# A change to a kernel

A Trainium2 kernel in raw Bass. Each change is traced through the code before it is run; then its result is given, and at the end why.

## The inputs

From the reference program:

~~~python
D_MODEL = 1024
BATCH = 1
SEQ = 256
DEPTH = 1
CONV_DIM = 512
CONV_WIDTH = 31
CONV_GROUPS = 8
N_HEADS = 8
HEAD_DIM = 64
ATTN_DIM = N_HEADS * HEAD_DIM
Q_BLOCK = 128
N_EXPERTS = 64
TOP_K = 8
N_GROUPS = 8
TOPK_GROUPS = 4
EXPERT_DIM = 256
SHARED_DIM = 256
ROUTED_SCALE = 2.5
TOKEN_CHUNK_MAX = 1024
EPS = 1e-6
OFF_CONV = 0
OFF_Q = OFF_CONV + 2 * CONV_DIM
OFF_K = OFF_Q + ATTN_DIM
OFF_V = OFF_K + ATTN_DIM
OFF_F = OFF_V + ATTN_DIM
OFF_GC = OFF_F + N_HEADS
OFF_GA = OFF_GC + D_MODEL
IN_COLS = OFF_GA + D_MODEL
kernel_name = "hybrid_conformer_fox_moe_block"
_drawn_inputs = setup_inputs
def setup_inputs(seed: int = 0) -> dict:
    key = jax.random.key(seed)
    ks = jax.random.split(key, 24)
    L, D = DEPTH, D_MODEL
    f32 = jnp.float32
    def nrm(k, shape, scale):
        return jax.random.normal(k, shape, f32) * scale
    return {
        "x": nrm(ks[0], (BATCH, SEQ, D), 1.0),
        "c": nrm(ks[1], (BATCH, D), 1.0),
        "w_ada": nrm(ks[2], (L, D, 6 * D), 0.1 * D ** -0.5),
        "b_ada": nrm(ks[3], (L, 6 * D), 0.02),
        "norm1_g": 1.0 + nrm(ks[4], (L, D), 0.02),
        "w_in": nrm(ks[5], (L, D, IN_COLS), D ** -0.5),
        "w_dw": nrm(ks[6], (L, CONV_WIDTH, CONV_DIM), CONV_WIDTH ** -0.5),
        "b_dw": nrm(ks[7], (L, CONV_DIM), 0.02),
        "conv_gn_g": 1.0 + nrm(ks[8], (L, CONV_DIM), 0.02),
        "conv_gn_b": nrm(ks[9], (L, CONV_DIM), 0.02),
        "w_conv_out": nrm(ks[10], (L, CONV_DIM, D), CONV_DIM ** -0.5),
        "q_norm_g": 1.0 + nrm(ks[11], (L, HEAD_DIM), 0.02),
        "k_norm_g": 1.0 + nrm(ks[12], (L, HEAD_DIM), 0.02),
        "b_forget": 2.0 + nrm(ks[13], (L, N_HEADS), 0.1),
        "w_attn_out": nrm(ks[14], (L, ATTN_DIM, D), ATTN_DIM ** -0.5),
        "w_out": nrm(ks[15], (L, D, D), D ** -0.5),
        "norm2_g": 1.0 + nrm(ks[16], (L, D), 0.02),
        "w_router": nrm(ks[17], (L, D, N_EXPERTS), D ** -0.5),
        "router_bias": nrm(ks[18], (L, N_EXPERTS), 0.01),
        "w_experts_gate_up": nrm(ks[19], (L, N_EXPERTS, D, 2 * EXPERT_DIM), D ** -0.5),
        "w_experts_down": nrm(ks[20], (L, N_EXPERTS, EXPERT_DIM, D), EXPERT_DIM ** -0.5),
        "w_shared_gate_up": nrm(ks[21], (L, D, 2 * SHARED_DIM), D ** -0.5),
        "w_shared_down": nrm(ks[22], (L, SHARED_DIM, D), SHARED_DIM ** -0.5),
    }
def setup_inputs(seed=0):
    import zlib
    import numpy as np
    out = dict(_drawn_inputs(seed))
    spreads = {}
    factors = {'b_ada': 3.036,
     'norm1_g': 8.0,
     'w_dw': 2.863,
     'b_dw': 8.0,
     'conv_gn_g': 8.0,
     'conv_gn_b': 8.0,
     'q_norm_g': 8.0,
     'k_norm_g': 8.0,
     'b_forget': 8.0,
     'w_attn_out': 3.801,
     'norm2_g': 8.0,
     'router_bias': 6.606}
    for name, (base, spread) in spreads.items():
        noise = np.random.default_rng([zlib.crc32(name.encode()), seed]).standard_normal(out[name].shape)
        drawn = base * np.exp(spread * noise) if base else spread * noise
        out[name] = __import__('jax').numpy.asarray(drawn.astype(out[name].dtype))
    for name, factor in factors.items():
        out[name] = (out[name] * factor).astype(out[name].dtype)
    return out
~~~

## The kernel

This version passes the check below. Parts that the changes do not touch are left out, as marked.

~~~python
import concourse.bass as bass
from concourse import mybir
from contextlib import ExitStack
def hybrid_conformer_fox_moe_block(
    nc, x, c, w_ada, b_ada, norm1_g, w_in, w_dw, b_dw, conv_gn_g, conv_gn_b, w_conv_out, q_norm_g,
    k_norm_g, b_forget, w_attn_out, w_out, norm2_g, w_router, router_bias, w_experts_gate_up,
    w_experts_down, w_shared_gate_up, w_shared_down, out,
):
    fp32, fp32r, i32, bf16 = mybir.dt.float32, mybir.dt.float32r, mybir.dt.int32, mybir.dt.bfloat16
    ALU = mybir.AluOpType
    ACT = mybir.ActivationFunctionType
    AX = mybir.AxisListType.X
    PART = 128
    SEQ, D = x.shape[1], x.shape[2]
    TH = SEQ // PART
    KD = D // PART
    TAPS, CONV = w_dw.shape[1], w_dw.shape[2]
    KC = CONV // PART
    HEADS, HD = b_forget.shape[1], q_norm_g.shape[1]
    E, F = w_experts_gate_up.shape[1], w_experts_down.shape[2]
    KF = F // PART
    ATT = HEADS * HD
    OFF_Q = 2 * CONV
    OFF_F = OFF_Q + 3 * ATT
    OFF_G = OFF_F + HEADS
    GROUPS, EPG, TOPG, TOPK = 8, 8, 4, 8
    ROUTED_SCALE = 2.5
    EPS = 1e-6
    W = 512
    SLOTS = SEQ * TOPK
    PADDED = SLOTS + PART
    NW = 4
    CAND = 2 * E
    T_START, T_EXP = 2, 2 + CAND
    GU, DN = KD * 2 * F, KF * D
    SLOTW = GU + DN
    NBUF = 5
    BUFW = KD * W
    NEG = -1.0e30
    LOWEST = -87.0
    WHOLE = 8388608.0
    ctx = ExitStack()
    with ctx:
        def sb(name, shape, dt=fp32):
            return ctx.enter_context(nc.sbuf_tensor(name, shape, dt))
        def sem(name):
            return ctx.enter_context(nc.semaphore(name))
        with nc.sbuf_tensor("ring", [PART, 4 * SLOTW], fp32) as ring:
            pass
        with nc.sbuf_tensor("first_weights", [PART, (NW - 1) * SLOTW], fp32) as first_weights:
            with nc.sbuf_tensor("split", [PART, SLOTW], fp32r) as split:
                pass
        raw = sb("raw", [PART, NW * SLOTW])
        with ExitStack() as early:
            def sbe(name, shape, dt=fp32):
                return early.enter_context(nc.sbuf_tensor(name, shape, dt))
# ... lines 57 to 60 left out
            headsum = sbe("headsum", [PART, 8, 32])
            headrow = sbe("headrow", [PART, 8, PART])
            wf = sbe("wf", [PART, KD, 32])
            fsel = sbe("fsel", [PART, HEADS])
# ... lines 65 to 80 left out
        SI = sb("SI", [PART, TH, PART])
        ST = sb("ST", [PART, SEQ], fp32r)
# ... lines 83 to 90 left out
        def view(t, at, n, k=None):
            v = t[:, at:at + n]
            return v if k is None else v.rearrange("p (k n) -> p k n", k=k)
        TAIL = NBUF * BUFW
        IN_SPLIT = TAIL - (NW - 1) * SLOTW
# ... lines 96 to 107 left out
        convrow = work[0:TAPS + 3, 0:CONV]
        qkrow = work[0:2, 512:640]
        crow = work[0:KD, 640:768]
        h1 = view(ring, TAIL + 2 * D, 2 * D, TH)
        vecrow = work[0:3 * KD, 768:896]
        sc_pad = view(work, 9344, KD * 32, KD)
        mod_row = view(work, 7296, 4 * W, 4)
        gate1, shift2 = view(ring, TAIL, D), view(ring, TAIL + D, D)
        h2 = view(ring, TAIL + 2 * D, 2 * D, TH)
        G2, n2g = view(ring, TAIL + 3 * D, D), view(work, D, D)
        bada = view(iota, 0, 1536, 3)
        adac = view(ring, TAIL + 2 * D, 2 * W, 2)
        AU = view(misc, 0, 1024, KC)
        BU = view(misc, 1024, 1024, KC)
        zf = work[0:HEADS, 9344:9600]
        za = work[0:HEADS, 9600:9856]
        zl = work[0:HEADS, 9856:10112]
        cum = small[0:HEADS, 0:256]
        b_shift, b_scale, g1col, shift1, G1, modt = (small[:, 256 + KD * i:256 + KD * (i + 1)] for i in range(6))
        rs16 = sg[:, :]
        fpart = view(work, 10112, SEQ)
        cdif = view(work, 10368, 1024, KC)
        prob = view(work, 12416, 768, 2)
        probT = view(work, 13184, 768, 2)
        h2T = view(work, 10368, 2048, KD)
        sq2 = view(work, 0, 2 * D, TH)
        shT = hT[:, 0:4, :].rearrange("p (m k) n -> p m (k n)", m=2)
        shg = hT[:, 4:8, :].rearrange("p (m k) n -> p m (k n)", m=2)
        r = {n: work[:, 3072 + 128 * i:3200 + 128 * i].rearrange("p (t e) -> p t e", t=TH)
             for i, n in enumerate(("z", "s", "b", "e", "m", "rep", "sel"))}
        rbias = work[:, 4096:4096 + E]
        top2 = work[:, 4160:4288].rearrange("p (t g e) -> p t g e", t=TH, g=GROUPS)
        gs = work[:, 4288:4304].rearrange("p (t g) -> p t g", t=TH)
        gtop = work[:, 4304:4320].rearrange("p (t g) -> p t g", t=TH)
        grep = work[:, 4320:4336].rearrange("p (t g) -> p t g", t=TH)
        top8 = work[:, 4336:4352].rearrange("p (t e) -> p t e", t=TH)
        gout = work[:, 4352:4368].rearrange("p (t g) -> p t g", t=TH)
        cnt = work[:, 4608:4672]
        incl = work[:, 4672:4736]
        first = work[:, 4736:4800]
        ecnt = work[:, 4930:4931]
        ecum = st2[0:E, 10:11]
        eend = st2[0:E, 12:13]
        slotT = ST[0:E, :]
        counts = work[:, 5200:5328]
        keyrow = work[:, 5328:5456]
        above = work[:, 5456:5584]
        perm = work[:, 5584:5712]
        left, keycol, rank, startv = (work[:, 5712 + i:5713 + i] for i in range(4))
        tcol = work[:, 5720:5723]
        many = work[0:1, 5724:5727]
        nb, na, other = (work[0:1, 5728 + i:5729 + i] for i in range(3))
        Emat = split[0:E, IN_SPLIT:IN_SPLIT + SLOTS]
        h2r = [y2[:, :, :],
               split[:, IN_SPLIT + 2 * D:].rearrange("p (t d) -> p t d", t=TH)]
        SS = split[:, 0:IN_SPLIT].rearrange("p (b t s) -> p b t s", b=2, t=TH)
        hs = work[:, :].rearrange("p (k s) -> p k s", k=KD)
        act = sg
        bank = [ctx.enter_context(nc.psum_tensor(f"bank{i}", [PART, W], fp32)) for i in range(8)]
        acc = bank[4:8]
        psU, psY, psM = bank[0], bank[1:3], bank[3]
        def cols(w, n):
            return w[0, :, n:n + W].rearrange("(k p) n -> p k n", p=PART)
        in_cols = [CONV, 0, OFF_Q, OFF_Q + ATT, OFF_Q + 2 * ATT] + [OFF_G + W * j for j in range(4)]
        order = [("mod", 0), ("mod", 1), ("mod", 2), ("mod", 3), ("in", 0), ("ada", 0), ("in", 1), ("ada", 1), ("ada", 2),
                 ("in", 2), ("ada", 3), ("in", 3), ("ada", 4), ("ada", 5), ("in", 4), ("ada", 6), ("ada", 7),
                 ("in", 5), ("in", 6), ("in", 7), ("in", 8)]
        column = {"mod": [W * j for j in (2, 0, 3, 1)], "ada": [W * (4 + j) for j in range(8)], "in": in_cols}
        pieces = [cols(w_in if kind == "in" else w_ada, column[kind][j]) for kind, j in order]
        pieces += [w_attn_out[0].rearrange("(k p) n -> p k n", p=PART),
                   w_conv_out[0].rearrange("(k p) n -> p k n", p=PART)]
        pieces += [cols(w_out, 0), cols(w_out, W), w_shared_gate_up[0].rearrange("(p k) n -> p k n", p=PART),
                   w_shared_down[0].rearrange("(k p) n -> p k n", p=PART)]
        (AOUT, COUT, WOUT, SHGU, SHD) = (21, 22, 23, 25, 26)
        MOD = [order.index(("mod", j)) for j in range(4)]
        ADA2 = [order.index(("ada", j)) for j in range(8)]
        UNIT_PIECE = [order.index(("in", u // 2)) for u in range(18)]
        def used_by():
            done = {"mod": lambda j: (mod_rows, j + 1), "in": lambda j: (unit_done, 2 * j + 2),
                    "ada": lambda j: (adac_ready, j + 1)}
            users = [done[kind](j) for kind, j in order]
            return users + [(ya_done, 4), (yc_done, 4), (mo_done, 3), (mo_done, 4), (sgu_done, 2), (shared_done, 1)]
        def piece(n):
            k, m = pieces[n].shape[1:]
            return view(ring, (n % NBUF) * BUFW, k * m, k)
        def w_gu(b):
            return view(raw, b * SLOTW, GU, KD)
        def w_dn(b):
            return view(raw, b * SLOTW + GU, DN, KF)
        piece_in = [sem(f"piece_in{i}") for i in range(NBUF)]
        gu_in = [sem(f"gu_in{i}") for i in range(NW)]
        dn_in = [sem(f"dn_in{i}") for i in range(NW)]
        x_in, row_in, vec_in, n2_in, bada_in, wf_in, bf_in, rw_in, rb_in, out_done = map(sem, (
            "x_in", "row_in", "vec_in", "n2_in", "bada_in", "wf_in", "bf_in", "rw_in", "rb_in", "out_done"))
        upad_zero, gates_ready, wf_zero, fpart_done, fpart_out = map(sem, (
            "upad_zero", "gates_ready", "wf_zero", "fpart_done", "fpart_out"))
        cst, pool_chain, sel_ready, aug_zero, iota_ready, pad_ready = map(sem, (
            "cst", "pool_chain", "sel_ready", "aug_zero", "iota_ready", "pad_ready"))
        dve_chain, act_chain = sem("dve_chain"), sem("act_chain")
        rowsT, rows_out, sc_ready, adac_ready, adac_pool, ada_scaled, cT_in, c_in = map(sem, (
            "rowsT", "rows_out", "sc_ready", "adac_ready", "adac_pool", "ada_scaled", "cT_in", "c_in"))
        ada_done, ada2_out = map(sem, ("ada_done", "ada2_out"))
        scpad_ready, mod_rows, mod_rows_out, mod_cols, mod_ready = map(sem, (
            "scpad_ready", "mod_rows", "mod_rows_out", "mod_cols", "mod_ready"))
        h1T_act, h1T_dve = map(sem, ("h1T_act", "h1T_dve"))
        ss_ready, sqrt_in, sqrt_out, h1_ready, h1T_ps = map(sem, (
            "ss_ready", "sqrt_in", "sqrt_out", "h1_ready", "h1T_ps"))
        unit_done, unit_out_dve, unit_out_act, f_done = map(sem, (
            "unit_done", "unit_out_dve", "unit_out_act", "f_done"))
        qkstat, qkrstd, qkb_done, qk_ready = map(sem, (
            "qkstat", "qkrstd", "qkb_done", "qk_ready"))
        gsig_ready, u_ready, conv_step, f_step = map(sem, ("gsig_ready", "u_ready", "conv_step", "f_step"))
        zf_ready, lf_ready, aug_ready = map(sem, ("zf_ready", "lf_ready", "aug_ready"))
        s_done, max_done, exp_done, p_ready, pT_done, pT_out, o_done, o_out = map(sem, (
            "s_done", "max_done", "exp_done", "p_ready", "pT_done", "pT_out", "o_done", "o_out"))
        mean_done, dmu_ready, csq_ready, var_done, crstd, cb_done, yn_ready, cT_ready = map(sem, (
            "mean_done", "dmu_ready", "csq_ready", "var_done", "crstd", "cb_done", "yn_ready", "cT_ready"))
        yc_done, yc_out, ya_done, ya_out, merged, mo_done, x1_ready = map(sem, (
            "yc_done", "yc_out", "ya_done", "ya_out", "merged", "mo_done", "x1_ready"))
        h2_ready, h2T_ps, h2T_ready, logit_done, sgu_done, shg_ready, shT_ready = map(sem, (
            "h2_ready", "h2T_ps", "h2T_ready", "logit_done", "sgu_done", "shg_ready", "shT_ready"))
        cnt_done, left_ready, tcol_ready, tally_ps, tally_in, tally_ready = map(sem, (
            "cnt_done", "left_ready", "tcol_ready", "tally_ps", "tally_in", "tally_ready"))
        z_ready, ez_ready, sel_out, rank_done, ecol_out, ecum_done, tabs_ps_in, tabs_ps, slotT_ps, slotT_out = map(sem, (
            "z_ready", "ez_ready", "sel_out", "rank_done", "ecol_out", "ecum_done", "tabs_ps_in", "tabs_ps",
            "slotT_ps", "slotT_out"))
        E_ready, m1_done, SS_ready, gather_ps, gather_out_act, gather_out_dve, tabs_ready = map(sem, (
            "E_ready", "m1_done", "SS_ready", "gather_ps", "gather_out_act", "gather_out_dve", "tabs_ready"))
        big_gu, trio_gu, big_dn, trio_dn, h2r_hi, h2r_lo = map(sem, (
            "big_gu", "trio_gu", "big_dn", "trio_dn", "h2r_hi", "h2r_lo"))
        hT_ready, silu_done, act_ready, t_done, aT_ready, si_ready, sit_done, st_ready = map(sem, (
            "hT_ready", "silu_done", "act_ready", "t_done", "aT_ready", "si_ready", "sit_done", "st_ready"))
        y_hi, y_lo, shared_done, all_done, fin_gated, fin_dve, fin_pool = map(sem, (
            "y_hi", "y_lo", "shared_done", "all_done", "fin_gated", "fin_dve", "fin_pool"))
        BIG, MID, SMALL = 1, 2, (0, 3)
        TRIO_COLS = [(MID, 0), (MID, 32), (SMALL[0], 64), (SMALL[1], 96)]
        TRIO_WINDOWS = [(MID, 0, 64), (SMALL[0], 64, 32), (SMALL[1], 96, 32)]
        def trio_rank(s, g, n_big, n_trio):
            return n_big + g if s == MID else n_big + n_trio + 2 * g + SMALL.index(s)
        def loop_counts(engine):
            n_trio = engine.value_load(tab[0:1, 0:1], min_val=2, max_val=19)
            n_big = engine.value_load(tab[0:1, 1:2], min_val=3, max_val=E - 1)
            return n_trio, n_big
        def window_of(engine, j):
            return engine.value_load(tab[0:1, bass.ds(j + T_START, 1)], min_val=0, max_val=SLOTS)
        def expert_of(engine, j):
            return engine.value_load(tab[0:1, bass.ds(j + T_EXP, 1)], min_val=0, max_val=E - 1)
        MOD_B = [1, 2, 3, 4]
        H1T_B = [5, 6, 7, 0]
        UNIT_B = [1, 2, 3, 4]
        UNITS = ["g", "g", "a", "a", "q", "q", "k", "k", "v", "v"] + ["m"] * 8
        S_B, PT_B, O_B, M_B = [0, 1, 3, 5], 2, 4, [6, 7]
        MEAN_B = [6, 5]
        ADA2_B = [7, 0, 7, 0, 7, 0, 7, 5]
        block = ctx.enter_context(nc.Block())
        @block.sync
        def _(sp):
            sp.dma_start(crow, c[0].rearrange("(k p) -> k p", p=PART)).then_inc(c_in, 16)
            sp.dma_start(bada[0:PART:32, :, :], b_ada[0].rearrange("(q k n) -> q k n", q=4, k=3)).then_inc(bada_in, 16)
            sp.dma_start(xs[:, :, :], x[0].rearrange("(t p) d -> p t d", p=PART)).then_inc(x_in, 16)
            users = used_by()
            for n in range(len(pieces)):
                if n >= NBUF:
                    sp.wait_ge(*users[n - NBUF])
                    sp.wait_ge(piece_in[n % NBUF], 16 * (n // NBUF))
                sp.dma_start(piece(n), pieces[n]).then_inc(piece_in[n % NBUF], 16)
            def load_gu(b, e):
                sp.dma_start(w_gu(b), w_experts_gate_up[0, bass.ds(e, 1), :, :].rearrange(
                    "o (p k) n -> p (o k) n", p=PART)).then_inc(gu_in[b], 16)
            def load_dn(b, e):
                sp.dma_start(w_dn(b), w_experts_down[0, bass.ds(e, 1), :, :].rearrange(
                    "o (p k) n -> p (o k) n", p=PART)).then_inc(dn_in[b], 16)
            sp.wait_ge(*users[COUT])
            sp.wait_ge(*users[WOUT])
            sp.wait_ge(*users[WOUT + 1])
            sp.wait_ge(tabs_ready, 1)
            e = expert_of(sp, 0)
            load_gu(BIG, e)
            load_dn(BIG, e)
            sp.wait_ge(tally_ready, 1)
            n_trio, n_big = loop_counts(sp)
# ... lines 289 to 297 left out
            def load_big(g):
                e = expert_of(sp, g)
                sp.wait_ge(big_gu, g)
                load_gu(BIG, e)
                sp.wait_ge(big_dn, g)
                load_dn(BIG, e)
# ... lines 304 to 321 left out
        def _(pool):
            chain = [0]
            def link(ins):
                chain[0] += 1
                ins.then_inc(pool_chain, 1)
                pool.wait_ge(pool_chain, chain[0])
# ... lines 328 to 332 left out
            link(pool.memset(headsum[:, :, :], 0.0))
            link(pool.memset(headrow[:, :, :], 0.0))
            for half in range(2):
                hr = headrow[:, :, half * HD:(half + 1) * HD].rearrange("p (a b) c -> p a b c", a=2)
                link(pool.affine_select(out=headsum[half * HD:(half + 1) * HD, :, :],
                                        in_=headsum[half * HD:(half + 1) * HD, :, :],
# ... lines 339 to 357 left out
            link(pool.iota(pcol[:, :], pattern=[[0, 1]], base=0, channel_multiplier=1,
                           allow_small_or_imprecise_dtypes=True))
            link(pool.tensor_scalar(expc[:, :], pcol[:, :], float(E), float(E), ALU.is_ge, ALU.mult))
            link(pool.tensor_scalar(offc[:, :], expc[:, :], float(PART // E), None, ALU.mult))
# ... lines 362 to 378 left out
            pool.iota(iota[:, :], pattern=[[1, PADDED]], base=0, channel_multiplier=0,
                      allow_small_or_imprecise_dtypes=True).then_inc(iota_ready, 1)
            pool.wait_ge(iota_ready, 1)
            pool.wait_ge(left_ready, 1)
# ... lines 383 to 401 left out
        def _(a):
            chain = [0]
            def link(ins):
                chain[0] += 1
                ins.then_inc(act_chain, 1)
                a.wait_ge(act_chain, chain[0])
# ... lines 408 to 426 left out
            for i in (0, 2):
                a.wait_ge(h1T_ps, i + 1)
                a.wait_ge(mod_ready, i + 2)
                for kk in range(2):
                    k = 2 * i + kk
                    a.activation(h1T[:, k, :], bank[H1T_B[i]][:, kk * SEQ:(kk + 1) * SEQ], ACT.Identity,
                                 scale=G1[:, k:k + 1], bias=shift1[:, k:k + 1]).then_inc(h1T_act, 1)
            def ada_out(j):
                dst = (gate1, shift2, G2, gate2[:, :])[j // 2][:, (j % 2) * W:(j % 2) * W + W]
                a.wait_ge(ada_done, j + 1)
                a.activation(dst, bank[ADA2_B[j]][:, :], ACT.Identity if j // 2 == 2 else ACT.Copy,
                             bias=1.0 if j // 2 == 2 else 0.0).then_inc(ada2_out, 1)
            for u, kind in enumerate(UNITS[:10]):
# ... lines 440 to 443 left out
                a.wait_ge(unit_done, u + 1)
                ps = bank[UNIT_B[u % 4]]
                ps2 = ps[:, :].rearrange("p (k n) -> p k n", k=2)
                if kind == "g":
# ... lines 448 to 461 left out
                if u == 7:
# ... lines 463 to 469 left out
                    a.wait_ge(qkstat, 2)
                    a.activation(rs16[:, :], rs16[:, :], ACT.Sqrt).then_inc(qkrstd, 1)
            def gate_out(h):
                a.wait_ge(unit_done, 10 + h + 1)
                a.activation(gates[:, 2 * h:2 * h + 2, :], bank[M_B[h % 2]][:, :].rearrange("p (k n) -> p k n", k=2),
                             ACT.Copy).then_inc(unit_out_act, 1)
            def head_exp(h):
                a.wait_ge(max_done, 2 * h + 2)
                if h >= 2:
                    a.wait_ge(pT_done, h - 1)
                ps, o = bank[S_B[h % 4]], 6 if h % 2 == 0 else 10
                a.activation(prob[:, h % 2, 0:PART], ps[:, 0:PART], ACT.Exp, bias=st2[:, o:o + 1],
                             accum_out=st2[:, o + 2:o + 3])
                a.activation(prob[:, h % 2, PART:3 * PART], ps[:, PART:3 * PART], ACT.Exp, bias=st2[:, o + 1:o + 2],
                             accum_out=st2[:, o + 3:o + 4]).then_inc(exp_done, 1)
# ... lines 485 to 501 left out
            a.wait_ge(crstd, 1)
            a.activation(rs16[:, :], rs16[:, :], ACT.Sqrt).then_inc(crstd, 1)
            for k in range(KC):
                a.wait_ge(yn_ready, k // 2 + 1)
                a.activation(cacc[:, k, :], sqb[:, k, :], ACT.Silu, scale=convc[:, k, TAPS + 1:TAPS + 2],
                             bias=convc[:, k, TAPS + 2:TAPS + 3]).then_inc(cT_ready, 1)
            def exp_z(t):
                a.wait_ge(z_ready, t + 1)
                a.activation(r["e"][:, t], r["z"][:, t], ACT.Exp, scale=-1.0).then_inc(ez_ready, 1)
            def h2_hi(t):
                a.wait_ge(h2_ready, 2 * t + 2)
                a.activation(h2r[0][:, t, :], h2[:, t, :], ACT.Copy).then_inc(h2r_hi, 1)
# ... lines 514 to 542 left out
            def big_input(g):
                p = window_of(a, g)
                a.activation(hT[:, :, :], hs[:, :, bass.ds(p, PART)], ACT.Copy).then_inc(hT_ready, 1)
            def trio_input(g):
                for s, c, n in TRIO_WINDOWS:
                    p = window_of(a, trio_rank(s, g, n_big, n_trio))
                    ins = a.activation(hT[:, :, c:c + n], hs[:, :, bass.ds(p, n)], ACT.Copy)
                ins.then_inc(hT_ready, 1)
            def gate():
                a.activation(sg[:, :].rearrange("s (k f) -> s f k", k=KF), psU[:, 0:F].rearrange("s (f k) -> s f k", k=KF),
                             ACT.Silu).then_inc(silu_done, 1)
            def turned(i):
                a.wait_ge(t_done, i + 1)
                a.activation(aT[:, :, :], psM[:, 0:F].rearrange("p (k n) -> p k n", k=KF), ACT.Copy).then_inc(aT_ready, 1)
            def outputs(i, down, count):
                a.wait_ge(down, count)
                a.wait_ge(st_ready, i + 2)
                for n in range(2):
                    a.activation(y2[:, 0, n * W:(n + 1) * W], psY[n][:, :], ACT.Copy, scale=wcol[:, 0:1]).then_inc(y_hi, 1)
# ... lines 562 to 580 left out
        def _(v):
            chain = [0]
            def link(ins):
                chain[0] += 1
                ins.then_inc(dve_chain, 1)
                v.wait_ge(dve_chain, chain[0])
            def rstd(t=0, n=TH):
                v.tensor_scalar(st2[:, 2 + t:2 + t + n], st2[:, t:t + n], 1.0 / D, EPS, ALU.mult, ALU.add).then_inc(sqrt_in, 1)
            def rstd2(done, t=0, n=TH):
                ms, root, r0, e, r1 = (st2[:, c + t:c + t + n] for c in (2, 4, 6, 8, 14))
                v.wait_ge(sqrt_out, done)
                link(v.reciprocal(r0, root))
                link(v.tensor_tensor(e, r0, r0, ALU.mult))
                link(v.tensor_tensor(e, e, ms, ALU.mult))
                link(v.tensor_scalar(e, e, -0.5, 1.5, ALU.mult, ALU.add))
                link(v.tensor_tensor(r1, r0, e, ALU.mult))
# ... lines 597 to 624 left out
            def mod_row_out(j):
                v.wait_ge(mod_rows, j + 1)
                v.tensor_copy(mod_row[:, j, :], bank[MOD_B[j]][:, :]).then_inc(mod_rows_out, 1)
            def mod_column(j):
                ks = slice(4 * (j // 2), 4 * (j // 2) + 4)
                b = bank[MOD_B[j]]
                v.wait_ge(mod_cols, j + 1)
                if j % 2 == 0:
                    link(v.tensor_tensor(modt[:, ks], b[:, 0:4], g1col[:, ks], ALU.mult))
                    v.tensor_tensor(G1[:, ks], modt[:, ks], b_scale[:, ks], ALU.add).then_inc(mod_ready, 1)
                else:
                    v.tensor_tensor(shift1[:, ks], b[:, 0:4], b_shift[:, ks], ALU.add).then_inc(mod_ready, 1)
            def h1_out(i):
                v.wait_ge(mod_ready, i + 1)
                v.wait_ge(h1T_ps, i + 1)
                for kk in range(2):
                    k = 2 * i + kk
                    v.tensor_scalar(h1T[:, k, :], bank[H1T_B[i]][:, kk * SEQ:(kk + 1) * SEQ], G1[:, k:k + 1],
                                    shift1[:, k:k + 1], ALU.mult, ALU.add).then_inc(h1T_dve, 1)
            mod_row_out(0)
# ... lines 645 to 656 left out
            def gated(u):
                v.wait_ge(unit_done, u + 1)
                v.wait_ge(unit_out_act, u - 1)
                k = 2 * (u - 2)
                v.tensor_tensor(upad[:, k:k + 2, TAPS - 1:TAPS - 1 + SEQ],
                                bank[UNIT_B[u % 4]][:, :].rearrange("p (k n) -> p k n", k=2),
                                gsig[:, k:k + 2, :], ALU.mult).then_inc(unit_out_dve, 1)
            gated(2)
# ... lines 665 to 672 left out
            def taps(n):
                first, last = taps_done[0], min(taps_done[0] + n, TAPS)
                taps_done[0] = last
                if first == last:
                    return
                with v.Fori(first, last) as j:
                    for k in range(KC):
                        v.wait_ge(conv_step, (j - 1) * KC + k + 1)
                        v.scalar_tensor_tensor(cacc[:, k, :], upad[:, k, bass.ds(j, SEQ)], convc[:, k, bass.ds(j, 1)],
                                               cacc[:, k, :], ALU.mult, ALU.add).then_inc(conv_step, 1)
# ... lines 683 to 689 left out
            v.wait_ge(qkstat, 1)
            v.tensor_scalar(rs16[:, :], bank[6][:, 0:SEQ], EPS, None, ALU.add).then_inc(qkstat, 1)
            ada_sum(11)
            v.wait_ge(qkrstd, 1)
            v.reciprocal(rs16[:, :], rs16[:, :]).then_inc(qkrstd, 1)
            v.wait_ge(lf_ready, 1)
            link(v.tensor_scalar(za, zf, 0.0, None, ALU.min))
# ... lines 697 to 705 left out
            for i in range(4):
                v.wait_ge(qkb_done, i + 1)
                v.scalar_tensor_tensor(qk[:, 2 * i:2 * i + 2, :], qk[:, 2 * i:2 * i + 2, :],
                                       qkg[:, i // 2:i // 2 + 1],
                                       bank[UNIT_B[i % 4]][:, :].rearrange("p (k n) -> p k n", k=2),
                                       ALU.mult, ALU.mult).then_inc(qk_ready, 1)
            def head_max(h):
                ps = bank[S_B[h % 4]]
                v.wait_ge(s_done, h + 1)
                o = 6 if h % 2 == 0 else 10
                v.tensor_reduce(st2[:, o:o + 1], ps[:, 0:PART], AX, ALU.max, negate=True).then_inc(max_done, 1)
                v.tensor_reduce(st2[:, o + 1:o + 2], ps[:, PART:3 * PART], AX, ALU.max, negate=True).then_inc(max_done, 1)
            def head_norm(h):
                o = 8 if h % 2 == 0 else 12
                v.wait_ge(exp_done, h + 1)
                link(v.reciprocal(st2[:, o:o + 2], st2[:, o:o + 2]))
                v.tensor_scalar(prob[:, h % 2, 0:PART], prob[:, h % 2, 0:PART], st2[:, o:o + 1], None, ALU.mult)
                v.tensor_scalar(prob[:, h % 2, PART:3 * PART], prob[:, h % 2, PART:3 * PART], st2[:, o + 1:o + 2],
                                None, ALU.mult).then_inc(p_ready, 1)
            def head_pT(h):
                v.wait_ge(pT_done, h + 1)
                if h >= 2:
                    v.wait_ge(o_done, h - 1)
                v.tensor_copy(probT[:, h % 2, :], bank[PT_B][:, 0:3 * PART]).then_inc(pT_out, 1)
            def head_out(h):
                if h % 2 == 1:
                    v.wait_ge(o_done, h + 1)
                    v.tensor_copy(oT[:, h // 2, :], bank[O_B][:, 0:SEQ]).then_inc(o_out, 1)
# ... lines 734 to 760 left out
            v.wait_ge(var_done, 1)
            v.tensor_scalar(rs16[:, :], bank[0][:, 0:SEQ], EPS, None, ALU.add).then_inc(crstd, 1)
            v.wait_ge(crstd, 2)
            v.reciprocal(rs16[:, :], rs16[:, :]).then_inc(crstd, 1)
            for i in range(2):
                v.wait_ge(cb_done, i + 1)
                v.tensor_tensor(sqb[:, 2 * i:2 * i + 2, :], cdif[:, 2 * i:2 * i + 2, :],
                                bank[1 + i][:, :].rearrange("p (k n) -> p k n", k=2), ALU.mult).then_inc(yn_ready, 1)
# ... lines 769 to 784 left out
            def h2_lo(t):
                v.wait_ge(h2r_hi, t + 1)
                v.wait_ge(h2T_ps, 2 * t + 2)
                v.tensor_tensor(h2r[1][:, t, :], h2[:, t, :], h2r[0][:, t, :].bitcast(fp32), ALU.subtract).then_inc(h2r_lo, 1)
            def clip(t):
                v.wait_ge(logit_done, t + 1)
                v.tensor_scalar(r["z"][:, t], bank[3 * t][:, 0:E], LOWEST, None, ALU.max).then_inc(z_ready, 1)
            for t in range(TH):
# ... lines 793 to 806 left out
                for i in range(2):
                    ks = slice(4 * i, 4 * i + 4)
                    v.tensor_tensor(h2[:, t, :].rearrange("q (k p) -> q p k", k=KD)[:, :, ks],
                                    sq2[:, t, :].rearrange("q (p k) -> q p k", k=KD)[:, :, ks],
# ... lines 811 to 867 left out
            def emat(q):
                qs = slice(q * W, (q + 1) * W)
                link(v.tensor_scalar(Emat[:, qs], iota[0:E, qs], eend[:, 0:1], None, ALU.is_ge))
                v.scalar_tensor_tensor(Emat[:, qs], iota[0:E, qs], ecum[:, 0:1], Emat[:, qs].bitcast(fp32),
                                       ALU.is_ge, ALU.subtract).then_inc(E_ready, 1)
# ... lines 873 to 876 left out
            def select(q):
                for t in range(TH):
                    v.wait_ge(m1_done, 2 * q + t + 1)
                    if q >= 2:
                        v.wait_ge(gather_ps, KD * (q - 1))
                    v.tensor_tensor(SS[:, q % 2, t, :], bank[(6 if q == 0 else 2) + t][:, :], iota[:, q * W:(q + 1) * W],
                                    ALU.is_equal).then_inc(SS_ready, 1)
# ... lines 884 to 901 left out
            def select_tokens(p, e, c, n):
                for t in range(TH):
                    ins = v.tensor_scalar(SI[:, t, c:c + n], iota[:, bass.ds(p, n)], slotm[:, t, bass.ds(e, 1)],
                                          wt[:, t, bass.ds(e, 1)], ALU.is_equal, ALU.mult)
                return ins
            def big_si(g):
                select_tokens(window_of(v, g), expert_of(v, g), 0, PART).then_inc(si_ready, 1)
            def trio_si(g):
                for s, c, n in TRIO_WINDOWS:
                    j = trio_rank(s, g, n_big, n_trio)
                    ins = select_tokens(window_of(v, j), expert_of(v, j), c, n)
                ins.then_inc(si_ready, 1)
            def product(i):
                v.wait_ge(silu_done, i + 1)
                v.tensor_tensor(act[:, :].rearrange("s (k f) -> s k f", k=KF), sg[:, :].rearrange("s (k f) -> s k f", k=KF),
                                psU[:, F:2 * F].rearrange("s (f k) -> s k f", k=KF), ALU.mult).then_inc(act_ready, 1)
                v.wait_ge(sit_done, i + 1)
                v.tensor_scalar(ST[:, :], psU[:, 0:SEQ], 0.0, None, ALU.is_gt)
                v.reduce_sum(wcol[:, 0:1], psU[:, 0:SEQ], AX).then_inc(st_ready, 1)
            def outputs(i):
                for n in range(2):
                    v.wait_ge(y_hi, i * 2 + n + 1)
                    v.scalar_tensor_tensor(y2[:, 1, n * W:(n + 1) * W], psY[n][:, :], wcol[:, 0:1],
                                           y2[:, 0, n * W:(n + 1) * W].bitcast(fp32), ALU.mult, ALU.subtract).then_inc(y_lo, 1)
# ... lines 926 to 948 left out
        def _(pe):
            mm, tr = nc.tensor.matmul, nc.tensor.transpose
            def arrived(n):
                pe.wait_ge(piece_in[n % NBUF], 16 * (n // NBUF + 1))
                return piece(n)
# ... lines 954 to 956 left out
            def ada(j):
                b = bank[ADA2_B[j - 4]]
                pe.wait_ge(adac_pool, j - 3)
                mm(b[:, :], ones[:, :], adac[:, j % 2, :], start=True, stop=True).then_inc(ada_done, 1)
            pe.wait_ge(row_in, 16 * 8)
            pe.wait_ge(vec_in, 32)
            n = TAPS + 3
            for k in range(KC):
                tr(bank[0][:, 64 + n * k:64 + n * (k + 1)], convrow[:, k * PART:(k + 1) * PART], ident[0:n, 0:n])
            tr(bank[0][:, 256:256 + 3 * KD], vecrow, ident[0:3 * KD, 0:3 * KD])
            tr(bank[0][:, 240:242], qkrow, ident[0:2, 0:2]).then_inc(rowsT, 1)
            def mod_piece(j):
                w, b = arrived(MOD[j]), bank[MOD_B[j]]
                for k in range(KD):
                    ins = mm(b[32 * (k % 4):32 * (k % 4) + 32, :], sc_pad[:, k, :], w[:, k, :], start=(k < 4), stop=(k >= 4))
                ins.then_inc(mod_rows, 1)
            def mod_columns(j):
                pe.wait_ge(mod_rows_out, j + 1)
                for m in range(4):
                    ins = mm(bank[MOD_B[j]][:, m:m + 1], mod_row[:, j, m * PART:(m + 1) * PART], ones[:, 0:1], start=True, stop=True)
                ins.then_inc(mod_cols, 1)
            pe.wait_ge(scpad_ready, 1)
            mod_piece(0)
            for i in range(4):
                for kk in range(2):
                    for t in range(TH):
                        if i == 0 and kk == 0:
                            pe.wait_ge(h1_ready, t + 1)
                        if i == 3 and kk == 0 and t == 0:
                            pe.wait_ge(rows_out, 1)
                        k = 2 * i + kk
                        ins = tr(bank[H1T_B[i]][:, kk * SEQ + t * PART:kk * SEQ + (t + 1) * PART],
                                 h1[:, t, k * PART:(k + 1) * PART], ident[:, :])
                ins.then_inc(h1T_ps, 1)
            for j in range(1, 4):
                mod_piece(j)
                mod_columns(j - 1)
            mod_columns(3)
            pe.wait_ge(h1T_act, 4)
            pe.wait_ge(h1T_dve, 4)
            def project_in(u, halves):
                w = piece(UNIT_PIECE[u])
                b = bank[UNIT_B[u % 4] if u < 10 else M_B[u % 2]]
                for kk in halves:
                    m = 2 * (u % 2) + kk
                    for k in range(KD):
                        ins = mm(b[:, kk * SEQ:(kk + 1) * SEQ], w[:, k, m * PART:(m + 1) * PART],
                                 h1T[:, k, :], start=(k == 0), stop=(k == KD - 1))
                if kk == 1:
                    ins.then_inc(unit_done, 1)
            def forget_and_stats():
                pe.wait_ge(sel_ready, 1)
                pe.wait_ge(fpart_out, 1)
                mm(bank[5][0:HEADS, 0:SEQ], fsel[:, :], fpart, start=True, stop=True).then_inc(f_done, 1)
                pe.wait_ge(unit_out_act, 6)
                for k in range(2 * KC):
                    q = 32 * (k % 4)
                    ins = mm(bank[6][q:q + 32, 0:SEQ], headsum[:, k, :], qksq[:, k, :], start=(k < 4), stop=(k >= 4))
                ins.then_inc(qkstat, 1)
            for u, kind in enumerate(UNITS[:10]):
                if u >= 4:
                    p = u - 4
                    if p in (2, 3):
                        pe.wait_ge(unit_out_dve, p - 1)
                    else:
                        pe.wait_ge(unit_out_act, p + 1 if p < 2 else p - 1)
                w = arrived(UNIT_PIECE[u])
                if kind == "v":
                    for k in range(KD):
                        if u == 8 and k == KD // 2:
                            forget_and_stats()
                        ins = mm(bank[UNIT_B[u % 4]][:, :], h1T[:, k, (u % 2) * PART:(u % 2 + 1) * PART], w[:, k, :],
                                 start=(k == 0), stop=(k == KD - 1))
                    ins.then_inc(unit_done, 1)
                else:
                    project_in(u, (0, 1))
                if u == 7:
                    pe.wait_ge(wf_in, 16)
                    for k in range(KD):
                        q = 32 * (k % 4)
                        ins = mm(bank[5][q:q + 32, 0:SEQ], wf[:, k, :], h1T[:, k, :], start=(k < 4), stop=(k >= 4))
                    ins.then_inc(fpart_done, 1)
                if u in (1, 3, 4, 5, 6, 7, 8, 9):
                    j = {1: 4, 3: 5, 4: 6, 5: 7, 6: 8, 7: 9, 8: 10, 9: 11}[u]
                    if j >= 6:
                        pe.wait_ge(ada2_out, j - 5)
                    if j == 11:
                        pe.wait_ge(zf_ready, 1)
                    ada(j)
            pe.wait_ge(qkrstd, 2)
            pe.wait_ge(unit_out_act, 8)
            for i in range(4):
                for kk in range(2):
                    ins = mm(bank[UNIT_B[i % 4]][:, kk * SEQ:(kk + 1) * SEQ], headrow[:, 2 * i + kk, :], rs16[:, :],
                             start=True, stop=True)
                ins.then_inc(qkb_done, 1)
            def scores(p):
                heads = (2 * p, 2 * p + 1)
                if p >= 2:
                    pe.wait_ge(exp_done, 2 * p - 2)
                for q, o, keys in ((0, 0, PART), (1, PART, SEQ)):
                    qs = slice(q * PART, (q + 1) * PART)
                    for h in heads:
                        base = 64 * (h % 2)
                        mm(bank[S_B[h % 4]][:, o:o + keys], qk[base:base + HD, p, qs], qk[base:base + HD, KC + p, 0:keys],
                           start=True, stop=False)
                    for h in heads:
                        base = 64 * (h % 2)
                        mm(bank[S_B[h % 4]][:, o:o + keys], AU[base:base + 40, p, qs], BU[base:base + 40, p, 0:keys],
                           start=False, stop=False)
                    for h in heads:
                        ins = mm(bank[S_B[h % 4]][:, o + keys - PART:o + keys], ident_b[:, :], causal[:, :], start=False, stop=True)
                        if q == 1:
                            ins.then_inc(s_done, 1)
            def transposes(h):
                pe.wait_ge(p_ready, h + 1)
                if h >= 1:
                    pe.wait_ge(pT_out, h)
                for i in range(3):
                    o = i * PART
                    ins = tr(bank[PT_B][:, o:o + PART], prob[:, h % 2, o:o + PART], ident[:, :])
                ins.then_inc(pT_done, 1)
            def values(p):
                b = bank[O_B]
                pe.wait_ge(pT_out, 2 * p + 2)
                if p >= 1:
                    pe.wait_ge(o_out, p)
                for c, pc, t, first in ((0, 0, 0, True), (PART, PART, 0, True), (PART, SEQ, 1, False)):
                    for h in (2 * p, 2 * p + 1):
                        base = 64 * (h % 2)
                        ins = mm(b[base:base + HD, c:c + PART], v_sb[:, t, h * HD:(h + 1) * HD], probT[:, h % 2, pc:pc + PART],
                                 start=first, stop=(c == 0 or not first))
                ins.then_inc(o_done, 2)
            arrived(UNIT_PIECE[10])
            project_in(10, (0,))
            pe.wait_ge(qk_ready, 4)
            pe.wait_ge(aug_ready, 1)
            pe.wait_ge(ada2_out, 6)
            pe.wait_ge(ada2_out, 7)
            scores(0)
            def gate_half(i):
                u = 10 + i // 2
                if i % 2 == 0:
                    arrived(UNIT_PIECE[u])
                    if u >= 12:
                        pe.wait_ge(unit_out_act, 8 + u - 11)
                project_in(u, (i % 2,))
            for p in range(HEADS // 2):
                if p == 0:
                    pe.wait_ge(ada2_out, 8)
                if p + 1 < HEADS // 2:
                    scores(p + 1)
                gate_half(4 * p + 1)
                transposes(2 * p)
                gate_half(4 * p + 2)
                transposes(2 * p + 1)
                gate_half(4 * p + 3)
                if p + 1 < HEADS // 2:
                    values(p)
                    gate_half(4 * p + 4)
                else:
                    pe.wait_ge(conv_step, TAPS * KC)
                    pe.wait_ge(unit_out_act, 15)
                    pe.wait_ge(ada2_out, 8)
                    for i in range(2):
                        for kk in range(2):
                            ins = mm(bank[MEAN_B[i]][:, kk * SEQ:(kk + 1) * SEQ], blk[:, :], cacc[:, 2 * i + kk, :], start=True, stop=True)
                        ins.then_inc(mean_done, 1)
                    values(p)
            def project(w, src, i, done):
                for kk in range(2):
                    m = 2 * i + kk
                    for k in range(KC):
                        ins = mm(bank[3 + i][:, kk * SEQ:(kk + 1) * SEQ], w[:, k, m * PART:(m + 1) * PART],
                                 src[:, k, :], start=(k == 0), stop=(k == KC - 1))
                ins.then_inc(done, 1)
            wa = arrived(AOUT)
            pe.wait_ge(o_out, 4)
            project(wa, oT, 0, ya_done)
            pe.wait_ge(csq_ready, 1)
            for k in range(KC):
                ins = mm(bank[0][32 * k:32 * k + 32, 0:SEQ], headsum[:, k, :], sqb[:, k, :], start=True, stop=True)
            ins.then_inc(var_done, 1)
            project(wa, oT, 1, ya_done)
            pe.wait_ge(dmu_ready, 2)
            project(wa, oT, 2, ya_done)
            pe.wait_ge(crstd, 3)
            for i in range(2):
                for kk in range(2):
                    ins = mm(bank[1 + i][:, kk * SEQ:(kk + 1) * SEQ], headrow[:, 2 * i + kk, :], rs16[:, :], start=True, stop=True)
                ins.then_inc(cb_done, 1)
            project(wa, oT, 3, ya_done)
            w = arrived(COUT)
            pe.wait_ge(cT_ready, KC)
            for i in range(4):
                pe.wait_ge(ya_out, i + 1)
                project(w, cacc, i, yc_done)
            pe.wait_ge(merged, 4)
            for t in range(TH):
                for n in range(2):
                    w = arrived(WOUT + n)
                    for k in range(KD):
                        ins = mm(bank[2 * t + n][:, :], gates[:, k, t * PART:(t + 1) * PART], w[:, k, :],
                                 start=(k == 0), stop=(k == KD - 1))
                    ins.then_inc(mo_done, 1)
            def h2_turned(t):
                for i in range(2):
                    pe.wait_ge(h2_ready, 2 * t + i + 1)
                    for kk in range(4):
                        k = 4 * i + kk
                        ins = tr(bank[4 + 2 * t + i][:, kk * PART:(kk + 1) * PART], h2[:, t, k * PART:(k + 1) * PART], ident[:, :])
                    ins.then_inc(h2T_ps, 1)
            def router_logits(t):
                for k in range(KD):
                    if k % 4 == 0:
                        pe.wait_ge(h2T_ready, 2 * t + k // 4 + 1)
                    ins = mm(bank[3 * t][:, 0:E], h2T[:, k, t * PART:(t + 1) * PART], router[:, k, :], start=(k == 0), stop=(k == KD - 1))
                ins.then_inc(logit_done, 1)
            def shared_up(t, m, ks=range(KD)):
                for k in ks:
                    ins = mm(bank[1 + m // 2][:, (m % 2) * SEQ + t * PART:(m % 2) * SEQ + (t + 1) * PART],
                             wsh[:, k, m * PART:(m + 1) * PART], h2T[:, k, t * PART:(t + 1) * PART], start=(k == 0), stop=(k == KD - 1))
                return ins
            pe.wait_ge(yc_out, 4)
            pe.wait_ge(rw_in, 16)
            h2_turned(0)
            router_logits(0)
            wsh = arrived(SHGU)
            pe.wait_ge(x1_ready, 2)
            shared_up(0, 0)
            shared_up(0, 1, range(0, 4))
            h2_turned(1)
            shared_up(0, 1, range(4, KD))
            pe.wait_ge(x1_ready, 4)
            router_logits(1)
            shared_up(1, 0)
            sel = r["sel"]
            shared_up(1, 1).then_inc(sgu_done, 1)
            shared_up(0, 2, range(0, 4))
            pe.wait_ge(sel_out, 2)
            for c in range(0, CAND, E):
                for t in range(TH):
                    mm(bank[0][c:c + E, 448:449], sel[:, t, :], ones[:, 0:1], start=(t == 0), stop=(t == TH - 1))
            for t in range(TH):
                ins = mm(bank[0][:, 128:128 + E], ones[:, :], sel[:, t, :], start=(t == 0), stop=(t == TH - 1))
            ins.then_inc(cnt_done, 1)
            pe.wait_ge(z_ready, 2)
            for t in range(TH):
                for s in range(t):
                    mm(bank[3][:, 256 + t * E:256 + (t + 1) * E], ones[:, :], sel[:, s, :], start=(s == 0), stop=False)
                ins = mm(bank[3][:, 256 + t * E:256 + (t + 1) * E], before[:, :], sel[:, t, :], start=(t == 0), stop=True)
            ins.then_inc(rank_done, 1)
            pe.wait_ge(ecol_out, 1)
            for c in range(0, CAND, E):
                ins = mm(bank[3][c:c + E, 448:449], before[0:E, 0:E], ecnt[0:E, :], start=True, stop=True)
            ins.then_inc(ecum_done, 1)
            shared_up(0, 2, range(4, KD))
            pe.wait_ge(tcol_ready, 3)
            mm(bank[6][0:1, 0:3], ones[:, 0:1], tcol, start=True, stop=True).then_inc(tally_ps, 1)
            shared_up(0, 3, range(0, 4))
            pe.wait_ge(tabs_ps_in, 1)
            mm(bank[7][0:1, 0:CAND], startv, perm, start=True, stop=True)
            mm(bank[7][0:1, CAND:2 * CAND], expc[:, :], perm, start=True, stop=True).then_inc(tabs_ps, 1)
            shared_up(0, 3, range(4, KD))
            pe.wait_ge(slotT_out, 1)
            for t in range(TH):
                ins = tr(bank[3][0:E, t * PART:(t + 1) * PART], slotm[:, t, :], ident[:, :])
            ins.then_inc(slotT_ps, 1)
            shared_up(1, 2)
            def shared_down():
                w = arrived(SHD)
                pe.wait_ge(shT_ready, 1)
                for t in range(TH):
                    for n in range(2):
                        for k in range(KF):
                            ins = mm(acc[2 * t + n][:, :], shT[:, k, t * PART:(t + 1) * PART], w[:, k, n * W:(n + 1) * W],
                                     start=(k == 0), stop=False)
                ins.then_inc(shared_done, 1)
            def select(q):
                pe.wait_ge(E_ready, q + 1)
                for t in range(TH):
                    if q >= 1:
                        pe.wait_ge(SS_ready, 2 * (q - 1) + t + 1)
                    mm(bank[(6 if q == 0 else 2) + t][:, :], slotT[:, t * PART:(t + 1) * PART], Emat[:, q * W:(q + 1) * W],
                       start=True, stop=True).then_inc(m1_done, 1)
            pe.wait_ge(tally_in, 1)
            pe.wait_ge(tabs_ready, 1)
# ... lines 1244 to 1266 left out
            PASSES = [(t, n, s) for t in range(TH) for n in range(2) for s in range(2)]
            def scatter(passes, stop=False):
                for t, n, s in passes:
                    ins = mm(acc[2 * t + n][:, :], ST[:, t * PART:(t + 1) * PART], y2[:, s, n * W:(n + 1) * W],
                             start=False, stop=(stop and s == 1))
                return ins
# ... lines 1273 to 1326 left out
            for i in range(2 * TH):
                scatter(PASSES[2 * i:2 * i + 2], stop=True).then_inc(all_done, 1)
_INS = ["x", "c", "w_ada", "b_ada", "norm1_g", "w_in", "w_dw", "b_dw", "conv_gn_g", "conv_gn_b", "w_conv_out",
        "q_norm_g", "k_norm_g", "b_forget", "w_attn_out", "w_out", "norm2_g", "w_router", "router_bias",
        "w_experts_gate_up", "w_experts_down", "w_shared_gate_up", "w_shared_down"]
def kernel(**inputs):
# ... lines 1333 to 1338 left out
    for name in _INS:
        a = _np.ascontiguousarray(inputs[name])
        arrays[f"in_{name}_dram"] = a
        args.append(nc.dram_tensor(f"in_{name}_dram", a.shape, _mybir.dt.from_np(a.dtype), kind="ExternalInput").ap())
    out = nc.dram_tensor("out_dram", inputs["x"].shape, _mybir.dt.float32, kind="ExternalOutput").ap()
# ... lines 1344 to 1346 left out
~~~

## The check

Each version is built for the chip and then run in the instruction-level simulator with its race detector on. The run must end, and the outputs must be finite and agree with the reference within bounds. A version can fail by a data race, a semaphore race, a deadlock, NaN or inf, wrong values, a read of memory that it has not written, or a refusal by the build. The simulator fills memory that was never written with NaN and refuses most reads of bytes that still belong to an earlier tile.

## Change 1, to the kernel above

~~~diff
--- before.py
+++ after.py
@@ -195,6 +195,7 @@
         def w_dn(b):
             return view(raw, b * SLOTW + GU, DN, KF)
         piece_in = [sem(f"piece_in{i}") for i in range(NBUF)]
+        qkb_half, cb_half = sem("qkb_half"), sem("cb_half")
         gu_in = [sem(f"gu_in{i}") for i in range(NW)]
         dn_in = [sem(f"dn_in{i}") for i in range(NW)]
         x_in, row_in, vec_in, n2_in, bada_in, wf_in, bf_in, rw_in, rb_in, out_done = map(sem, (
@@ -1045,11 +1046,16 @@
                     ada(j)
             pe.wait_ge(qkrstd, 2)
             pe.wait_ge(unit_out_act, 8)
-            for i in range(4):
-                for kk in range(2):
-                    ins = mm(bank[UNIT_B[i % 4]][:, kk * SEQ:(kk + 1) * SEQ], headrow[:, 2 * i + kk, :], rs16[:, :],
+            for rnd in ((0, 3, 5, 6), (1, 2, 4, 7)):
+                for k in rnd:
+                    g = slice(32 * (k % 4), 32 * (k % 4) + 32)
+                    ins = mm(bank[UNIT_B[k // 2]][:, (k % 2) * SEQ:(k % 2 + 1) * SEQ], headrow[g, k, :], rs16[g, :],
                              start=True, stop=True)
-                ins.then_inc(qkb_done, 1)
+                    if rnd[0] == 1:
+                        ins.then_inc(qkb_done, 1)
+                if rnd[0] == 0:
+                    ins.then_inc(qkb_half, 1)
+                    pe.wait_ge(qkb_half, 1)
             def scores(p):
                 heads = (2 * p, 2 * p + 1)
                 if p >= 2:
@@ -1141,10 +1147,14 @@
             pe.wait_ge(dmu_ready, 2)
             project(wa, oT, 2, ya_done)
             pe.wait_ge(crstd, 3)
-            for i in range(2):
-                for kk in range(2):
-                    ins = mm(bank[1 + i][:, kk * SEQ:(kk + 1) * SEQ], headrow[:, 2 * i + kk, :], rs16[:, :], start=True, stop=True)
-                ins.then_inc(cb_done, 1)
+            for k in (0, 2, 1, 3):
+                g = slice(32 * k, 32 * k + 32)
+                ins = mm(bank[1 + k // 2][:, (k % 2) * SEQ:(k % 2 + 1) * SEQ], headrow[g, k, :], rs16[g, :], start=True, stop=True)
+                if k == 2:
+                    ins.then_inc(cb_half, 1)
+                    pe.wait_ge(cb_half, 1)
+                if k % 2 == 1:
+                    ins.then_inc(cb_done, 1)
             project(wa, oT, 3, ya_done)
             w = arrived(COUT)
             pe.wait_ge(cT_ready, KC)
~~~

### Trace

1. Hunks in order.
 - Hunk 1 adds two semaphores, `qkb_half` and `cb_half`.
 - Hunk 2 is the q/k broadcast on PE. It changes the contraction from 128 rows to the 32 rows `g` of `headrow` and `rs16`, in the order (0,3,5,6) then (1,2,4,7). It writes banks 1 to 4 with increments on `qkb_done`, and adds a PE wait between the rounds.
 - Hunk 3 is the conv broadcast: 32 rows each, order 0,2,1,3, banks 1 and 2, `cb_done`, with a wait on `cb_half`.

2. Semaphore space. The printed names are 13 in the three lists, then 10, 5, 6, 2, 8, 2, 5, 2, 5, 4, 4, 4, 3, 8, 8, 7, 7, 6, 10, 7, 6, 8 and 7. That totals 147, and 149 with the two new ones. The Trainium skill's overview gives 256 per NeuronCore, of which some are reserved, so there is likely room. Both names are created before the block, and each is incremented once and waited once, by PE only.

3. Does dropping 96 rows change the q/k value? The statistics are written by `mm(bank[6][q:q + 32, 0:SEQ], headsum[:, k, :], qksq[:, k, :], start=(k < 4), stop=(k >= 4))` with `q = 32 * (k % 4)`. Chunk k's sums therefore exist only in quadrant k%4: chunk 0 in rows 0-31, chunk 3 in 96-127, chunk 5 in 32-63, chunk 6 in 64-95, chunk 7 in 96-127. `rs16` keeps that partition layout through `v.tensor_scalar(rs16[:, :], bank[6][:, 0:SEQ], EPS, ...)`, Sqrt and reciprocal.
 The new slice `g = slice(32 * (k % 4), ...)` picks exactly that quadrant. The `headrow` selects are partly left out. The tensor is memset to 0 first, and an old full-height product gives chunk k's own factor only if its nonzero rows lie where chunk k's statistic lies. Any other row would have added another chunk's value, or about 1/sqrt(EPS) = 1000 from an empty sum. The dropped terms are therefore zero times finite.

4. Conv value. The statistics are `mm(bank[0][32 * k:32 * k + 32, 0:SEQ], headsum[:, k, :], sqb[:, k, :], ...)` for k = 0..3. The reader uses `g = slice(32 * k, 32 * k + 32)` with `headrow[g, k, :]`. The quadrants agree for k = 0 (0-31), 1 (32-63), 2 (64-95) and 3 (96-127). The argument of step 3 applies to the same `headrow` entries.

5. Are the operands legal? Stationary `headrow[g, k, :]` is [32, 128], moving `rs16[g, :]` is [32, 256], and the output is [128, 256] fp32, 1 KiB of one bank. Both operands start at the same partition, one of 0/32/64/96. The Trainium skill's TensorE page allows those row starts and describes K=32 row tiles at all four of them. The output starts at partition 0, column tile 0, with M = 128. The dtypes are the same tensors as before.

6. Do different row tiles now meet in one bank? The Trainium skill's PSUM page says two TensorE writes from different row tiles of one tiling mode into one bank and quadrant collide. Round 1:
 - k=0: rows 0, bank `UNIT_B[0]`=1, columns 0-255.
 - k=3: rows 96, `UNIT_B[1]`=2, columns 256-511.
 - k=5: rows 32, `UNIT_B[2]`=3, columns 256-511.
 - k=6: rows 64, `UNIT_B[3]`=4, columns 0-255.
 These are four distinct banks.
 Round 2:
 - k=1: rows 32, bank 1, columns 256-511.
 - k=2: rows 64, bank 2, columns 0-255.
 - k=4: rows 0, bank 3, columns 0-255.
 - k=7: rows 96, bank 4, columns 256-511.
 Again these are distinct. Across rounds each bank sees two row tiles, (0,32), (96,64), (32,0) and (64,96), so the separation has to come from the wait.

7. Does the wait separate them? After the inner loop of round 1, `ins` is k=6, and `ins.then_inc(qkb_half, 1)` is followed by `pe.wait_ge(qkb_half, 1)`. The increment sits on the matmul itself, so it fires on completion. The TensorE page states that matmuls start and complete in program order, also for concurrent row tiles, and that a single increment on the last one is sound. k=0, 3 and 5 are thus complete when k=1 issues. In round 2 `rnd[0]` is 1, so the second half-wait does not run and cannot ask for a second count.

8. `qkb_done` counts. In round 2 `rnd[0] == 1` holds for each k, so there are increments after k=1, 2, 4 and 7, giving 1, 2, 3 and 4. DVE waits `qkb_done, i + 1` and reads bank `UNIT_B[i % 4]` whole:
 - i=0 needs k=0,1: bank 1, count 1, both written.
 - i=1 needs k=2,3: bank 2, k=3 from round 1, k=2 at count 2.
 - i=2 needs k=4,5: k=4 at count 3.
 - i=3 needs k=6,7: k=7 at count 4.
 While DVE reads bank 1, PE writes banks 2, 3 and 4, then bank 6 in `project_in(10, (0,))`. Reader and writer share no bank.

9. Can `start=True` on the second half spoil the first? It clears the bank's bits, not the data, and no later matmul accumulates onto the first half. For bank 2 the halves arrive in reverse column order, with the same result.

10. Neighbours on PE. Earlier writes to banks 1 to 4 are units 6 to 9, read out before `pe.wait_ge(unit_out_act, 8)` and the `qkrstd` 2 wait, both kept ahead of the block. The last full-height matmul nearby, `ada(11)`, goes to bank `ADA2_B[7]`=5. After the block, bank 6 takes gate unit 10, and scores wait `qk_ready` 4, which needs all four broadcasts. No wait was removed.

11. Conv order by hand.
 - k=0: rows 0, bank 1, columns 0-255.
 - k=2: rows 64, bank 2, columns 0-255, increments `cb_half`, then PE waits for 1.
 - k=1: rows 32, bank 1, columns 256-511, `cb_done` 1.
 - k=3: rows 96, bank 2, columns 256-511, `cb_done` 2.
 `k % 2 == 1` selects only 1 and 3. DVE at i=0 reads bank 1, complete at count 1 with k=0 behind `cb_half`; at i=1 it reads bank 2 after k=3. While DVE reads bank 1, PE writes bank 2 and then bank 6 through `project(wa, oT, 3, ya_done)`. The preceding `project(wa, oT, 2, ...)` is in bank 5. The concurrent pairs are k=0 with k=2 and k=1 with k=3, each on different banks.

12. Deadlock? Each new wait follows its own increment on the same queue, and that matmul's inputs are already guarded by `qkrstd` 2 or `crstd` 3. Nothing outside PE has to act before the wait is met.

13. Weighing. No fault stands. The riskiest new access is k=1 on rows 32 writing bank 1 after k=0 on rows 0, closed by `pe.wait_ge(qkb_half, 1)`, and its conv twin closed by `pe.wait_ge(cb_half, 1)`. What remains is the left-out part of the `headrow` construction, bound by the layout argument of step 3, and the builder's handling of a row tile at 96. The forecast is that the version passes.

Verdict before the run: it passes the check (chance of passing: 91 in 100).

### Result

The version passed the check. It also gave the right result on a Trainium2 chip.

## Why change 1 passed

A near version failed with a data race:

~~~text
PsumBankConflict: PSUM bank conflict (core 0): PE WRITE(bank1) and the earlier PE WRITE(bank1) both use PSUM bank 1, partitions 0-31, and nothing orders them: the earlier instruction is PE instruction #241 and engine PE is only synchronized with PE instructions through #239. PSUM collision: two Tensor Engine matmuls from different row tiles (stationary operands at SBUF partitions 0 and 32, tiling mode 32x128) write the same PSUM bank quadrant (partitions 0-127 and 0-127) without ordering. The PE array runs different row tiles of one tiling mode concurrently; on trn2 this is NRT error 1004 (PSUM_COLLISION) at 4 or more fp32 columns per matmul and silently wrong sums at 1-2 columns.
[cut]
~~~

From that version to this one:

~~~diff
--- before.py
+++ after.py
@@ -196,4 +196,5 @@
             return view(raw, b * SLOTW + GU, DN, KF)
         piece_in = [sem(f"piece_in{i}") for i in range(NBUF)]
+        qkb_half, cb_half = sem("qkb_half"), sem("cb_half")
         gu_in = [sem(f"gu_in{i}") for i in range(NW)]
         dn_in = [sem(f"dn_in{i}") for i in range(NW)]
@@ -1053,4 +1054,7 @@
                     if rnd[0] == 1:
                         ins.then_inc(qkb_done, 1)
+                if rnd[0] == 0:
+                    ins.then_inc(qkb_half, 1)
+                    pe.wait_ge(qkb_half, 1)
             def scores(p):
                 heads = (2 * p, 2 * p + 1)
@@ -1147,4 +1151,7 @@
                 g = slice(32 * k, 32 * k + 32)
                 ins = mm(bank[1 + k // 2][:, (k % 2) * SEQ:(k % 2 + 1) * SEQ], headrow[g, k, :], rs16[g, :], start=True, stop=True)
+                if k == 2:
+                    ins.then_inc(cb_half, 1)
+                    pe.wait_ge(cb_half, 1)
                 if k % 2 == 1:
                     ins.then_inc(cb_done, 1)
~~~

The most fragile place is bank 1. `k=0` contracts `headrow[g, k, :]` on rows 0-31 into columns 0-255, and `k=1` contracts rows 32-63 into columns 256-511 of the same bank and quadrants.

The deciding rule is in the Trainium skill's PSUM page and in the message: TensorE writes from different row tiles of one tiling mode into one bank quadrant must be ordered, and disjoint columns do not help. In the new version `ins.then_inc(qkb_half, 1)` sits on the matmul `k=6`, and `pe.wait_ge(qkb_half, 1)` stands before `k=1`. By the TensorE page matmuls complete in program order, so `k=0`, 3 and 5 are complete as well. Inside a round the banks are 1, 2, 3, 4, all different. The conv half does the same with `cb_half` after `k=2`.

The near version lacked only these semaphores and waits. Its message names bank 1, operands at partitions 0 and 32 and tiling mode 32x128, which fits `k=0` against `k=1`. The conv pair has the same bank and rows, but the instruction number points to the q/k pair: the earlier write is PE instruction #241, and the printed code issues 239 matmuls and transposes before the q/k broadcast and far more than 241 before the conv one.

The earlier kernel used all 128 rows in both broadcasts, so there was a single row tile and nothing to order.

The trace in hindsight. The forecast was right. Steps 6, 7 and 11 decided it: the round and bank table, the increment on `k=6`, and the twin on `k=2`. The bank lists, the `qkb_done` counts 1 to 4 and the semaphore total of 147 plus 2 recount correctly. Step 9 is incomplete: bank 3 also receives its halves in reverse column order, `k=5` before `k=4`.

Step 3 rested on the left-out part of the `headrow` construction and inferred its layout from the old product being correct. The pass settles that doubt, since other nonzero rows would have changed the values. The pass and the chip run also settle the doubt about a row tile at 96.

To carry over. When a full-height matmul is cut into 32-row tiles, list bank and row tile for each matmul in issue order, and check that a completion wait on PE or an explicit drain stands between any two that write one bank quadrant from different row tiles of one tiling mode, even at disjoint columns.
